# A change to a kernel

A Trainium2 kernel in raw Bass. Each change is traced through the code before it is run; then its result is given, and at the end why.

## The inputs

From the reference program:

~~~python
D_MODEL = 1024
BATCH = 1
SEQ = 256
DEPTH = 2
N_A_LAYERS = DEPTH // 2
N_B_LAYERS = DEPTH - N_A_LAYERS
D_FF = 2816
RWKV_HEAD = 64
RWKV_HEADS = D_MODEL // RWKV_HEAD
LORA_DECAY = 64
LORA_AAA = 64
LORA_GATE = 160
RWKV_LN_EPS = 64e-5
N_SHIFT_MIX = 6
DIFF_HEAD = 64
DIFF_HEADS = D_MODEL // (2 * DIFF_HEAD)
DIFF_V_HEAD = 2 * DIFF_HEAD
Q_BLOCK = 128
NORM_EPS = 1e-6
SUBLN_EPS = 1e-5
DEPTH_2 = 1
CHUNK = 64
HEAD_DIM = 64
RMS_EPS = 1e-6
NEG_INF = -1e30
SWA_Q_HEADS = 8
SWA_KV_HEADS = 2
SWA_GROUP = SWA_Q_HEADS // SWA_KV_HEADS
SWA_WINDOW = 128
SWA_WINDOW_CHUNKS = SWA_WINDOW // CHUNK
SWA_KEYS = (SWA_WINDOW_CHUNKS + 1) * CHUNK
SWA_WIDTH = SWA_Q_HEADS * HEAD_DIM
SWA_KV_WIDTH = SWA_KV_HEADS * HEAD_DIM
SB_HEADS = 8
SB_WIDTH = SB_HEADS * HEAD_DIM
SB_BLOCK = 128
N_BRANCHES = 2
IN_WIDTH = SWA_WIDTH + 2 * SWA_KV_WIDTH + 3 * SB_WIDTH + N_BRANCHES * D_MODEL
PEER_HEADS = 8
PEER_N_KEYS = 128
PEER_N_EXPERTS = PEER_N_KEYS * PEER_N_KEYS
PEER_QUERY_DIM = 256
def setup_inputs(seed=0):
    out = dict(first_inputs(seed))
    for name, value in second_inputs(seed + 1).items():
        if name != "x":
            out[name + "_2"] = value
    return out
def setup_inputs(seed=0):
    import zlib
    import numpy as np
    out = dict(_drawn_inputs(seed))
    spreads = {}
    factors = {'mix_norm': 2.719,
     'rwkv_w1': 4.083,
     'rwkv_w2': 4.118,
     'rwkv_a0': 2.799,
     'rwkv_k_k': 5.094,
     'rwkv_k_a': 4.238,
     'rwkv_ln_g': 4.64,
     'rwkv_ln_b': 3.757,
     'kv_norm': 3.61,
     'k_norm': 4.727,
     'diff_q_norm': 4.956,
     'diff_subln': 5.141,
     'mix_norm_gain_2': 3.862,
     'gate_bias_2': 2.985,
     'swa_q_gain_2': 8.0,
     'swa_k_gain_2': 8.0,
     'swa_sinks_2': 6.143,
     'ffn_norm_gain_2': 15.98}
    for name, (base, spread) in spreads.items():
        noise = np.random.default_rng([zlib.crc32(name.encode()), seed]).standard_normal(out[name].shape)
        drawn = base * np.exp(spread * noise) if base else spread * noise
        out[name] = jnp.asarray(drawn.astype(out[name].dtype))
    for name, factor in factors.items():
        out[name] = (out[name] * factor).astype(out[name].dtype)
    return out
~~~

## The kernel

This version passes the check below. Parts that the changes do not touch are left out, as marked.

~~~python
import math
from contextlib import ExitStack
import numpy as np
import concourse.bass as bass
import concourse.mybir as mybir
from concourse.alu_op_type import AluOpType as ALU
F32 = mybir.dt.float32
F32R = mybir.dt.float32r
U32 = mybir.dt.uint32
BF16 = mybir.dt.bfloat16
ACT = mybir.ActivationFunctionType
AX = mybir.AxisListType
P = 128
T = 256
TB = T // P
D = 1024
KC = D // P
# ... lines 18 to 22 left out
LINE = 16
# ... lines 24 to 26 left out
HD = 64
# ... lines 28 to 46 left out
    out, at = {}, 0
# ... lines 48 to 74 left out
    def mark(self, *keys, by=1):
        self.count += by
        for key in keys:
            self.values[key] = self.count
        return self.semaphore, by
# ... lines 80 to 164 left out
def bank(k, name, emptied, key):
    b = k.bank_order[k.bank_turn % len(k.bank_order)]
    k.bank_turn += 1
    if k.bank_emptied[b]:
        before, at = k.bank_emptied[b]
        k.tensor.wait_ge(*before.at(at))
    k.bank_emptied[b] = (emptied, key)
    k.bank_of[name] = b
    return k.psum[:, b, :]
def banks_in_turn(k):
    at = k.bank_turn % len(k.bank_order)
    return k.bank_order[at:] + k.bank_order[:at]
def keep_running(k, ps, n):
    still = k.ident.bitcast(BF16)
    for _ in range(n):
        k.tensor.matmul(ps[:, 0:2 * P], still[:, 0:P], still, start=True, stop=True)
# ... lines 181 to 195 left out
def feature_major(k, ps, src, ready=None, passed=None):
    n, pair = take(k)
    pair = tuple(t.rearrange("p (k n) -> p k n", k=KC) for t in pair)
    for c in range(KC):
        if ready:
            ready(c)
        ins = products(k, ps, part(pair, EVERY, c, EVERY), part(src, EVERY, c, EVERY), c == 0, c == KC - 1)
        if passed:
            passed(c, ins)
    ins.then_inc(*k.tile_used.mark(n))
    return n
def feature_major_side_by_side(k, ps, both, ready=None):
# ... lines 208 to 214 left out
        ins = k.tensor.matmul(ps, high[:, c, :], both[:, c, :, :], start=(c == 0), stop=(c == KC - 1),
                              skip_group_check=True)
# ... lines 217 to 222 left out
        ps = bank(k, (stage, g), k.features_out, (stage, g))
# ... lines 224 to 228 left out
    at, end = FIRST[stage]
    rows = TILE // width
    for g in range((end - at) * rows // chunks):
        ps = [bank(k, (stage, tb, g), out, (stage, tb, g)) for tb in range(TB)]
# ... lines 233 to 247 left out
def turn(k, ps, src, n=4):
    for c in range(n):
        ins = k.tensor.transpose(ps[:, c * P:(c + 1) * P], src[:, c * P:(c + 1) * P], k.ident)
# ... lines 251 to 254 left out
    after = NORMS[s]
    return k.x_loaded[tb].at("x") if after is None else k.x_updated.at((after, tb, half))
def scalar_norm(k, s, xn, whole, ahead, parts=True):
    scalar = k.scalar
    for tb in range(TB):
        for half in range(2):
# ... lines 261 to 270 left out
        for half in range(2):
# ... lines 272 to 274 left out
def vector_norm(k, s, xn, whole, gain, ahead, parts=True):
# ... lines 276 to 286 left out
    def low(tb, half):
        chunks = slice(4 * half, 4 * half + 4)
        vector.wait_ge(*k.h_high_made.at((s, tb, half)))
        vector.tensor_tensor(k.hT[1][:, chunks, block(tb)], whole[:, chunks, block(tb)],
                             k.hT[0][:, chunks, block(tb)].bitcast(F32), ALU.subtract).then_inc(
                                 *k.h_low_made.mark((s, tb, half)))
    for i, (tb, half) in enumerate(pieces):
        chunks = slice(4 * half, 4 * half + 4)
        vector.wait_ge(*k.x_turned.at((s, tb, half)))
        vector.tensor_tensor(whole[:, chunks, block(tb)],
                             result(k, ("norm", s, tb, half)).rearrange("p (c t) -> p c t", t=P),
                             spread(gain[:, chunks], P), ALU.mult).then_inc(*k.gain_applied.mark((s, tb, half)))
# ... lines 299 to 311 left out
        for half in range(2):
# ... lines 313 to 336 left out
        ps = bank(k, ("x", s, c), k.h_low_made, (s, c))
# ... lines 338 to 342 left out
def scalar_x(k, s, ahead, to=None):
    scalar, to = k.scalar, to or k.hT
# ... lines 345 to 352 left out
    for c in range(KC):
        scalar.wait_ge(*k.x_turned.at((s, c)))
        scalar.activation(to[0][:, c, :], result(k, ("x", s, c))[:, 0:T], ACT.Copy, scale=gain_of(k, s, c)).then_inc(
# ... lines 356 to 358 left out
def vector_x(k, s, ahead, to=None):
    vector, to = k.vector, to or k.hT
    for c in range(KC):
        vector.wait_ge(*k.h_high_made.at((s, c)))
        vector.scalar_tensor_tensor(out=to[1][:, c, :], in0=result(k, ("x", s, c))[:, 0:T], scalar=gain_of(k, s, c),
                                    in1=to[0][:, c, :].bitcast(F32), op0=ALU.mult, op1=ALU.subtract).then_inc(
# ... lines 365 to 384 left out
    ps = bank(k, (s, "root"), k.low_sum_out, (s, "root"))
    k.tensor.wait_ge(*k.root_spread.at((s, "diagonal")))
    k.tensor.matmul(ps[:, 0:T], ones, diagonal, start=True, stop=True).then_inc(*k.x_turned.mark((s, "root")))
def scalar_spread_root(k, s, dst):
    k.scalar.wait_ge(*k.x_turned.at((s, "root")))
    k.scalar.activation(dst, result(k, (s, "root"))[:, 0:T], ACT.Copy).then_inc(*k.low_sum_out.mark((s, "root")))
# ... lines 391 to 399 left out
def vector_add(k, stage, tile):
    vector = k.vector
    for g in range(2):
        split_low(k, tile(g) + SLOTS)
        for tb in range(TB):
            vector.wait_ge(*(k.tile_used.at(tile(g)) if tb else k.bank_summed.at((stage, tb, g))))
# ... lines 406 to 409 left out
def tensor_ffn(k, s):
# ... lines 411 to 414 left out
    def down(f):
# ... lines 416 to 421 left out
        for tb, half in ((0, 0), (1, 0), (0, 1), (1, 1)):
            still = part((r["hidden_high"], r["hidden_low"]), EVERY, f % 3, block(tb))
            ins = products(k, k.psum[:, 2 * tb + half, :], still, part(pair, EVERY, half_of(half)), f == 0, f == FC - 1)
            if f == FC - 1 and (tb, half) != (1, 1):
                ins.then_inc(*k.bank_summed.mark((s, tb, half)))
# ... lines 427 to 437 left out
        for half in range(2):
            k.bank_emptied[2 * tb + half] = (k.x_updated, (s, tb, half))
    use_banks(k, range(8))
def scalar_ffn(k, s):
    scalar, r, base = k.scalar, k.room[s], FIRST[s][0]
    scalar_x(k, s, base + SLOTS)
    for f in range(FC):
# ... lines 445 to 450 left out
        scalar.activation(r["act"][:, f % 3, 1, :], result(k, (s, f, "gate"))[:, T:2 * T], ACT.Copy).then_inc(
# ... lines 452 to 454 left out
        scalar.activation(r["act"][:, f % 3, 0, :], result(k, (s, f, "up"))[:, T:2 * T], ACT.Copy).then_inc(
# ... lines 456 to 464 left out
        scalar.activation(r["hidden_high"][:, f % 3, :], r["act"][:, f % 3, 0, :], ACT.Copy).then_inc(
            *k.hidden_high_made.mark((s, f)))
    split_high(k, base + FFN_TILES - 1 + SLOTS)
def vector_ffn(k, s):
# ... lines 469 to 472 left out
    for f in range(FC):
# ... lines 474 to 493 left out
        vector.tensor_tensor(r["hidden_low"][:, n, :], r["act"][:, n, 0, :], r["hidden_high"][:, n, :].bitcast(F32),
                             ALU.subtract).then_inc(*k.hidden_low_made.mark((s, f)))
    last = base + FFN_TILES - 1
    split_low(k, last + SLOTS - 1)
    for tb, half in ((0, 0), (1, 0), (0, 1), (1, 1)):
        vector.wait_ge(*(k.tile_used.at(last) if (tb, half) == (1, 1) else k.bank_summed.at((s, tb, half))))
# ... lines 500 to 566 left out
MIXED = {1: 0, 3: 1, 4: 0, 5: 2, 0: 1, 2: 0}
def tensor_rwkv(k):
# ... lines 569 to 571 left out
    def mix_ready(n):
        return lambda c: c % 4 or tensor.wait_ge(*k.mix_low_made.at((n, c // 4)))
    other = k.room["rwkv"]["mixed"]
    tensor_features(k, "w_k", other, mix_ready(1), fill=68)
    def low_rank(name, n, weights, width):
        ps = bank(k, name, k.lora_hidden, name)
        tensor.wait_ge(*k.mixed.at((n, 1)))
        for c in range(KC):
            ins = tensor.matmul(ps[0:width, 0:T], weights(c), r["whole"][MIXED[n]][:, c, :], start=(c == 0),
# ... lines 581 to 584 left out
    ps = [bank(k, name, k.lora_hidden, name) for name, _, _ in pair]
    for name, n, _ in pair:
        tensor.wait_ge(*k.mixed.at((n, 1)))
    for c in range(KC):
        for i, (name, n, rows) in enumerate(pair):
            ins = tensor.matmul(ps[i][rows, 0:T], r["w_in"][:, c, rows], r["whole"][MIXED[n]][:, c, :], start=(c == 0),
# ... lines 591 to 596 left out
        ps = [bank(k, (name, c), k.lora_out, (name, c)) for name, _, _ in pair]
# ... lines 598 to 602 left out
    ps = bank(k, "norms", k.key_norm, "largest")
# ... lines 604 to 606 left out
        ins = tensor.matmul(ps[0:HEADS, 0:T], r["sel"][:, c, :], r["square"][:, c * T:(c + 1) * T], start=(c == 0),
                            stop=(c == KC - 1))
# ... lines 609 to 622 left out
    for c in range(0, KC, 2):
        ps = bank(k, ("spread", c), k.key_normed, c)
        for i in range(2):
            ins = tensor.matmul(ps[:, i * T:(i + 1) * T], r["spreading"][:, (c + i) * P:(c + i + 1) * P], r["inverse_norm"],
                                start=True, stop=True)
# ... lines 628 to 635 stand in the diff
                tensor_scan_products(k, tb, "MT", "b_s", "a_s", k.mt_made)
    tensor.wait_ge(*k.scaled.at("k"))
    tensor_scan_products(k, 0, "MAK", "k_s", "a_s", k.masked)
    values = r["whole"][MIXED[2]]
    for g in range(2):
        if g:
            tensor_bonus(k)
        ps = [bank(k, ("w_v", tb, g), k.v_out, ("w_v", tb, g)) for tb in range(TB)]
        for c0 in range(0, KC, 2):
            n, tile = take_whole(k)
            tile = tile.rearrange("p (k n) -> p k n", k=2)
            if c0 % 4 == 0:
                tensor.wait_ge(*k.mixed.at((2, c0 // 4)))
# ... lines 649 to 662 left out
    ps = bank(k, "bonus", k.scaled, "bonus")
# ... lines 664 to 678 left out
def tensor_w_o(k):
    tensor, first = k.tensor, FIRST["w_o"][0]
    early = {}
    def pass_tile(ps, pair, tb, c0):
        for c in range(2):
            if (c0 + c) % 4 == 0:
                tensor.wait_ge(*k.y_low_made.at((tb, (c0 + c) // 4)))
            ins = products(k, ps, part(k.hT, EVERY, c0 + c, block(tb)), part(pair, EVERY, c, EVERY), c0 + c == 0,
                           c0 + c == KC - 1)
        return ins
    for g in range(2):
        ps = [bank(k, ("w_o", tb, g), k.x_updated, ("w_o", tb, g)) for tb in range(TB)]
        for c0 in range(0, KC, 2):
# ... lines 692 to 702 left out
            if c0 + 2 == KC:
                last.then_inc(*k.bank_summed.mark(("w_o", 0, g)))
# ... lines 705 to 708 left out
    ps = bank(k, ("turned y", tb, half), k.y_low_made, (tb, half))
# ... lines 710 to 715 left out
        ps = [bank(k, (kind, tb, 2 * gg + h), taken_out, (kind, tb, 2 * gg + h)) for h in range(2)]
# ... lines 717 to 729 left out
        ps = [bank(k, ("X5", tb, beta), out[tb], ("X5", tb, beta)) for beta in range(2)]
# ... lines 731 to 739 left out
        ps = [bank(k, ("TIT5", tb, beta), out[tb], ("TIT5", tb, beta)) for beta in range(2)]
# ... lines 741 to 760 left out
    for half in range(2):
        ps = bank(k, ("X6", 0, half), out[0], ("X6", 0, half))
# ... lines 763 to 767 left out
    for half in range(2):
        ps = bank(k, ("X6", 1, half), out[1], ("X6", 1, half)), bank(k, ("TIT6", 0, half), out[0], ("TIT6", 0, half))
# ... lines 770 to 776 left out
    for half in range(2):
        ps = bank(k, ("TIT6", 1, half), out[1], ("TIT6", 1, half))
# ... lines 779 to 801 left out
    for half in range(2):
# ... lines 803 to 805 left out
    for half in range(2):
# ... lines 807 to 816 left out
    def add(ps, half, term, first=False, last=False):
# ... lines 818 to 827 left out
        ps = per_head("w", tb, half)
# ... lines 829 to 841 left out
        ps = per_head("y", tb, half)
# ... lines 843 to 852 left out
        ps = bank(k, "state", k.state_made, "S0")
# ... lines 854 to 875 left out
    for half in range(2):
# ... lines 877 to 880 left out
    for half in range(2):
        y(0, half, y_known(0, half))
    for half in range(2):
        w(1, half)
    known = [y_known(1, 0)]
    for half in range(2):
        u(1, half)
    known.append(y_known(1, 1))
    for half in range(2):
        tensor_turn_y(k, 0, half)
    for half in range(2):
        y(1, half, known[half])
def vector_rwkv(k):
# ... lines 894 to 898 left out
    vector.tensor_tensor(dx[:, :, 1:T], h[:, :, 0:T - 1], h[:, :, 1:T], ALU.subtract)
    vector.tensor_scalar(dx[:, :, 0:1], h[:, :, 0:1], -1.0, None, ALU.mult).then_inc(*k.dx_made.mark("dx"))
    vector.wait_ge(*k.dx_made.at("dx"))
    def mix(n, half):
        whole, mu = r["whole"][MIXED[n]], col(k, "mu", n)
        for c in range(4 * half, 4 * half + 4):
            ins = vector.scalar_tensor_tensor(out=whole[:, c, :], in0=dx[:, c, :], scalar=mu[:, c:c + 1], in1=h[:, c, :],
# ... lines 906 to 912 stand in the diff
                             ALU.subtract).then_inc(*k.mix_low_made.mark((n, half)))
    mix(1, 0)
# ... lines 915 to 938 left out
        ins = vector.tensor_tensor_scan(r["sums"][:, cols], r["keep"], r["sig"][:, cols], 0.0, ALU.mult, ALU.add)
# ... lines 940 to 944 left out
    vector.tensor_tensor(blk(r["centred"]), blk(r["sums"]), spread(mid, P), ALU.subtract).then_inc(
        *k.decays.mark("centred"))
    mid_b, end_b = mid.rearrange("p (c b) -> p c b", b=TB), end.rearrange("p (c b) -> p c b", b=TB)
    vector.tensor_tensor(r["carry_scale"], end_b[:, :, 0], mid_b[:, :, 0], ALU.subtract).then_inc(*k.decays.mark("c0"))
# ... lines 949 to 976 left out
        cols, ps = half_of(g), result(k, ("w_r", g))
# ... lines 978 to 1017 left out
def vector_scan(k, substitute):
# ... lines 1019 to 1024 left out
    def copy(key, to, source):
        vector.wait_ge(*k.level_products.at(key))
        vector.tensor_copy(to, source).then_inc(*k.inverted_by_vector.mark(key))
# ... lines 1028 to 1048 left out
    S0, ps = r["S0"], result(k, "state")
# ... lines 1050 to 1054 left out
        half = slice(h * HD, (h + 1) * HD)
# ... lines 1056 to 1064 left out
    for half in range(2):
        vector_y_low(k, 0, half)
    for half in range(2):
# ... lines 1068 to 1076 left out
def vector_centring(k):
# ... lines 1078 to 1085 left out
    vector.tensor_tensor(S0, S0, spread(r["s_mean"], HD), ALU.subtract).then_inc(*done.mark("centred"))
# ... lines 1087 to 1091 left out
def vector_head_norm(k, half):
# ... lines 1093 to 1101 left out
    vector.tensor_tensor(heads, heads, spread(mean, HD), ALU.subtract).then_inc(*done.mark(("centred", 0, half)))
# ... lines 1103 to 1141 left out
def vector_y_low(k, tb, half):
    chunks = slice(4 * half, 4 * half + 4)
    k.vector.wait_ge(*k.y_high_made.at((tb, half)))
    k.vector.tensor_tensor(k.hT[1][:, chunks, block(tb)],
                           result(k, ("turned y", tb, half)).rearrange("p (c t) -> p c t", t=P),
                           k.hT[0][:, chunks, block(tb)].bitcast(F32), ALU.subtract).then_inc(
                               *k.y_low_made.mark((tb, half)))
def scalar_rwkv(k):
    scalar, r = k.scalar, k.room["rwkv"]
    first_k, first_r, first_v = (FIRST[name][0] for name in ("w_k", "w_r", "w_v"))
    scalar_norm(k, "rwkv", r["xn"], r["h"], first_k + SLOTS, parts=False)
    def hidden(name, dst, rows, func):
# ... lines 1154 to 1160 stand in the diff
            *k.mix_high_made.mark((n, half)))
    def evac_k(g):
        split_high(k, first_k + 2 * g + 1 + SLOTS)
        scalar.wait_ge(*k.tile_used.at(first_k + 2 * g + 1))
        ps = result(k, ("w_k", g))
        scalar.activation(r["kT"][:, 2 * g:2 * g + 2, :], ps.rearrange("p (c t) -> p c t", t=T), ACT.Copy)
# ... lines 1167 to 1178 left out
    for half in range(2):
# ... lines 1180 to 1183 left out
    hidden("lora_a", r["hidden_a"], slice(64, P), ACT.Copy)
# ... lines 1185 to 1189 left out
    for half in range(2):
# ... lines 1191 to 1201 left out
        ins = scalar.activation(r["rate"][:, c * T:(c + 1) * T], r["aT"][:, c, :], ACT.Identity,
                                scale=col(k, "k_a")[:, c:c + 1], bias=r["one_less_k_a"][:, c:c + 1])
    ins.then_inc(*k.decayed.mark("rate"))
    scalar.wait_ge(*k.decays.at("centred"))
    scalar.wait_ge(*k.mixed.at((2, 1)))
    scalar.activation(r["first"], r["mid"], ACT.Exp, scale=DECAY)
    scalar.activation(r["p_in"], r["centred"], ACT.Exp, scale=-DECAY).then_inc(*k.decayed.mark("in"))
    for tb in range(TB):
        for g in range(2):
            scalar.wait_ge(*k.lora_used.at(("g", tb, g)))
            scalar.activation(r["g_tok"][:, tb, half_of(g)], result(k, ("g", tb, g)), ACT.Copy).then_inc(
# ... lines 1213 to 1219 left out
    for tb in range(TB):
        for g in range(4):
            scalar.wait_ge(*k.scan_products.at(("MT", tb, g // 2)))
            scalar.activation(r["MT"][:, four(g, tb), :], result(k, ("MT", tb, g)).rearrange("p (h t) -> p h t", t=P),
                              ACT.Copy).then_inc(*k.mt_made.mark(("MT", tb, g)))
# ... lines 1225 to 1229 left out
        ins = scalar.activation(r["diagonal"][rows, :, :], r["MT"][rows, :, rows], ACT.Copy)
    ins.then_inc(*k.mt_made.mark("diagonal"))
    for g in range(2):
        scalar.wait_ge(*k.tile_used.at(first_v + 4 * g + 3))
        for tb in range(TB):
            scalar.activation(r["v_tok"][:, tb, half_of(g)], result(k, ("w_v", tb, g)), ACT.Copy).then_inc(
# ... lines 1236 to 1254 left out
def scalar_y_high(k, tb, half):
    k.scalar.wait_ge(*k.y_turned.at((tb, half)))
    k.scalar.activation(k.hT[0][:, 4 * half:4 * half + 4, block(tb)], result(k, ("turned y", tb, half)).rearrange(
        "p (c t) -> p c t", t=P), ACT.Copy).then_inc(*k.y_high_made.mark((tb, half)))
def scalar_scan(k):
    scalar, r = k.scalar, k.room["rwkv"]
    def per_head(name, tb, half, dst):
        scalar.wait_ge(*k.per_head_done.at((name, tb, half)))
        scalar.activation(dst[:, half_of(half)], result(k, (name, tb, half)), ACT.Copy).then_inc(
            *k.per_head_out.mark((name, tb, half)))
    def copy(key, to, source):
        scalar.wait_ge(*k.level_products.at(key))
        scalar.activation(to, source, ACT.Copy).then_inc(*k.inverted_by_scalar.mark(key))
    steps = take_out_inverses(k, 0, copy)
    next(steps)
    for half in range(2):
        per_head("w", 0, half, r["wbuf"])
    next(steps)
    for name, dst in (("b", r["b_tok"]), ("k", r["k_tok"])):
        for i in range(2):
            scalar.wait_ge(*k.tokens_turned.at(name + str(i)))
            scalar.activation(dst[:, half_of(i)], result(k, ("tok", name, i)), ACT.Copy).then_inc(
# ... lines 1277 to 1279 left out
    for half in range(2):
        per_head("u", 0, half, r["ubuf"])
    split_high(k, FIRST["w_o"][0] + SLOTS)
    for half in range(2):
        per_head("y", 0, half, r["y"])
    for half in range(2):
        per_head("w", 1, half, r["wbuf"])
    for half in range(2):
        scalar_head_squares(k, 0, half)
    for half in range(2):
        per_head("u", 1, half, r["ubuf"])
    for half in range(2):
        scalar_y_high(k, 0, half)
    for half in range(2):
        scalar_head_squares(k, 1, half)
    for half in range(2):
# ... lines 1296 to 1321 left out
        for half in range(2):
# ... lines 1323 to 1359 left out
    r.update(whole=fm(scratch[:, 0, :]), xn=tm(scratch[:, 1, :]), k_tok=tm(scratch[:, 2, :]), square=scratch[:, 0, 0:BANK],
             kT=fm(shared[:, 0, :]), v_tok=tm(shared[:, 1, :]))
# ... lines 1362 to 1373 left out
def scalar_kv(k):
    scalar, r, first = k.scalar, k.room["kv"], FIRST["w_kv"][0]
    scalar_x(k, "kv", first + SLOTS)
    for g in range(4):
# ... lines 1378 to 1380 left out
        for tb in range(TB):
            dst = (r["k_tok"] if g < 2 else r["v_tok"])[:, tb, half_of(g % 2)]
            scalar.wait_ge(*root_known(k, "kv", tb))
            scalar.activation(dst, result(k, ("w_kv", tb, g)), ACT.Copy, scale=root(k, tb)).then_inc(
# ... lines 1385 to 1420 left out
def diff_rooms(k):
    r = k.room["diff"]
    u = lambda i: r["arena"][:, i, :]
    r.update(whole=fm(u(0)), xn=tm(u(1)), q_tok=tm(u(1)), o_tok=tm(u(1)), square=u(2)[:, 0:BANK], qT=fm(u(4)),
# ... lines 1425 to 1445 left out
def tensor_diff(k):
# ... lines 1447 to 1450 left out
    def query_tile(i, ps):
# ... lines 1452 to 1454 left out
        for tb in range(TB):
            for c in range(c0, c0 + 2):
                if tb == 0 and g == 0:
                    tensor.wait_ge(*k.h_low_made.at(("diff", c)))
                ins = products(k, ps[tb], part(k.hT, EVERY, c, block(tb)), part(pair, EVERY, c - c0, EVERY), c == 0,
                               c == KC - 1)
            if tb == 0 and c0 + 2 == KC:
                ins.then_inc(*k.bank_summed.mark(("diff_w_q", tb, g)))
# ... lines 1463 to 1470 left out
    def scores(n):
        h, qb = DIFF_UNITS[n]
# ... lines 1473 to 1478 stand in the diff
            tensor.matmul(ps[m][:, 0:keys], r["slopes"][:, h, :], r["distance"][:, T - keys:T], start=True, stop=False)
        if h % 4 == 0 and qb == 0:
# ... lines 1481 to 1486 left out
    def turn_weights(n):
        h, qb = DIFF_UNITS[n]
        weights = r["work"](n)[:, 2 * T:2 * T + (qb + 1) * P]
        ps = bank(k, ("turned", n), k.turned_out, n)
        tensor.wait_ge(*k.weights_made.at(n))
        turn(k, ps, weights, qb + 1).then_inc(*k.weights_turned.mark(n))
    def values(n):
        h, qb = DIFF_UNITS[n]
        ps = bank(k, ("values", n), k.attended, n)
        tensor.wait_ge(*k.turned_out.at(n))
# ... lines 1497 to 1505 left out
    def out_tile(i, ps):
# ... lines 1507 to 1509 left out
        for tb in range(TB):
            if c0 % 4 == 0:
                tensor.wait_ge(*k.out_low_made.at((tb, c0 // 4)))
            for c in range(2):
                ins = products(k, ps[g][tb], part(k.hT, EVERY, c0 + c, block(tb)), part(pair, EVERY, c, EVERY), c0 + c == 0,
                               c0 + c == KC - 1)
            if tb == 0 and c0 + 2 == KC:
                ins.then_inc(*k.bank_summed.mark(("diff_w_o", tb, g)))
        ins.then_inc(*k.tile_used.mark(n))
    ps = query_banks(0)
    for i in range(4):
        query_tile(i, ps)
    ps = query_banks(1)
# ... lines 1523 to 1556 left out
def scalar_diff(k):
    scalar, r, first = k.scalar, k.room["diff"], FIRST["diff_w_q"][0]
    scalar_x(k, "diff", first + SLOTS)
    def copy_queries(g):
        for tb in range(TB):
            if tb == 0:
                scalar.wait_ge(*k.bank_summed.at(("diff_w_q", tb, g)))
# ... lines 1564 to 1566 left out
            scalar.activation(r["piece"](tb, g), result(k, ("diff_w_q", tb, g)), ACT.Copy, scale=root(k, tb)).then_inc(
# ... lines 1568 to 1580 left out
    def turned(n):
        h, qb = DIFF_UNITS[n]
        scalar.wait_ge(*k.weights_turned.at(n))
        scalar.activation(r["turned"](n)[:, 0:(qb + 1) * P], result(k, ("turned", n))[:, 0:(qb + 1) * P], ACT.Copy).then_inc(
# ... lines 1585 to 1590 left out
    def out_high(half):
        for tb in range(TB):
            scalar.wait_ge(*k.out_turned.at((tb, half)))
            scalar.activation(k.hT[0][:, 4 * half:4 * half + 4, block(tb)], result(k, ("out", tb, half)).rearrange(
                "p (c t) -> p c t", t=P), ACT.Copy, scale=r["subln"]).then_inc(*k.out_high_made.mark((tb, half)))
# ... lines 1596 to 1617 left out
def vector_diff(k):
# ... lines 1619 to 1623 left out
        ins = vector.tensor_scalar(r["slopes"][:, h, :], k.ident, 2.0 ** (-8.0 * (h + 1) / DH), None, ALU.mult)
# ... lines 1625 to 1650 left out
    vector.tensor_tensor(r["neg_lam"], r["sums"][:, 1:2], r["sums"][:, 0:1], ALU.subtract).then_inc(*done.mark())
    vector.wait_ge(*done.now())
    vector.tensor_scalar(r["neg_lam"], r["neg_lam"], LAM_INIT, None, ALU.subtract).then_inc(*done.mark("lam"))
# ... lines 1654 to 1675 left out
    def out_norm(half, blocks=range(TB)):
# ... lines 1677 to 1680 left out
    def out_scale(half, blocks=range(TB)):
# ... lines 1682 to 1684 left out
    def out_low(half):
        chunks = slice(4 * half, 4 * half + 4)
        for tb in range(TB):
            vector.wait_ge(*k.out_high_made.at((tb, half)))
            vector.scalar_tensor_tensor(out=k.hT[1][:, chunks, block(tb)],
                                        in0=result(k, ("out", tb, half)).rearrange("p (c t) -> p c t", t=P),
                                        scalar=r["subln"], in1=k.hT[0][:, chunks, block(tb)].bitcast(F32), op0=ALU.mult,
                                        op1=ALU.subtract).then_inc(*k.out_low_made.mark((tb, half)))
# ... lines 1693 to 1727 left out
    for half in range(2):
# ... lines 1729 to 1734 left out
    r.update(window=m[:, 0:3 * P], before=m[:, 3 * P:6 * P], before_neg=m[:, 6 * P:9 * P], bias=u(0), sinks=k.small[:, 16:24],
             ones=u(9)[:, 0:P], diagonal=u(9)[:, P:P + T], root=u(9)[:, P + T:P + 2 * T], q_a=tm(u(1))[:, :, 0:BANK],
             kv_a=u(2)[:, 0:2 * T].rearrange("p (b c) -> p b c", b=TB),
             k_dup=u(2)[:, 2 * T:4 * T].rearrange("p (b g d i) -> p b g d i", b=TB, g=2, d=2),
             qbT=fm(u(3))[:, 0:4, :], kbT=fm(u(3))[:, 4:8, :], v_b=u(4)[:, 0:D].rearrange("p (b c) -> p b c", b=TB),
             gates=[u(5), u(6)], qaT=fm(u(7))[:, 0:4, :], kaT=fm(u(7))[:, 4:6, :], square=u(8)[:, 0:BANK],
# ... lines 1741 to 1771 left out
def tensor_mix2(k):
    tensor, r = k.tensor, k.room["mix2"]
    tensor_x(k, "mix2")
    tensor_tokens(k, "in_q_a", k.hT, k.tokens_copied, x_by_token(k, "mix2"))
    tensor_tokens(k, "in_kv_a", k.hT, k.tokens_copied, width=T)
    tensor_spread_root(k, "mix2", r["ones"], r["diagonal"])
    first = FIRST["in_qk_b"][0]
    for g in range(4):
        ps = bank(k, ("in_qk_b", g), k.features_out if g < 2 else k.ka_made, ("in_qk_b", g))
        feature_major(k, ps[:, 0:T], k.hT)
        feature_major(k, ps[:, T:2 * T], k.hT)
# ... lines 1783 to 1791 left out
    tensor_tokens(k, "in_v_b", k.hT, k.tokens_copied)
    for b in range(2):
        before, key = k.bank_emptied[b]
# ... lines 1795 to 1801 left out
    def scores(n):
        c, qb, stick = MIX2_UNITS[n]
        keys = (qb + 1) * P
        qT, kT, chunk = (r["qbT"], r["kbT"], c) if stick else (r["qaT"], r["kaT"], c // 2)
        ps = [bank(k, ("scores2", n, h), k.scores_out, (2, n, h)) for h in range(2)]
        for h in range(2):
            rows = slice(h * HD, (h + 1) * HD)
            ins = tensor.matmul(ps[h][:, 0:keys], qT[rows, c, block(qb)], kT[rows, chunk, 0:keys], start=True, stop=True)
        ins.then_inc(*k.scores_done.mark((2, n)))
# ... lines 1811 to 1818 stand in the diff
        blocks = qb + 1
        v = r["v_b"] if stick else r["kv_a"]
        ps = bank(k, ("values2", n), k.attended, (2, n))
        tensor.wait_ge(*(k.turned_out if stick else k.window_turned_out).at((2, n)))
        for h in range(2):
            head = 2 * c + h
            at = head * HD if stick else P + head // 4 * HD
# ... lines 1826 to 1830 left out
    def gate(i):
# ... lines 1832 to 1834 left out
        for tb in range(TB):
            if c0 == 0 and g:
                tensor.wait_ge(*k.gates_biased.at((tb, g - 1)))
            for c in range(2):
                ins = products(k, k.psum[:, tb, :], part(k.hT, EVERY, c0 + c, block(tb)), part(pair, EVERY, c, EVERY),
# ... lines 1840 to 1842 left out
    last_stick, last_window = (max(n for n in range(units) if MIX2_UNITS[n][2] == stick) for stick in (True, False))
# ... lines 1844 to 1850 left out
    for step in range(units + 4):
        for late in (6, 5, 4, 3):
# ... lines 1853 to 1855 left out
            stick = MIX2_UNITS[n][2]
            if late == (5 if stick else 4):
                values(n)
            if late == (4 if stick else 3):
# ... lines 1860 to 1873 left out
    for half in range(2):
        for tb in range(TB):
            ps = bank(k, ("merged", tb, half), k.merged_low_made, (tb, half))
            tensor.wait_ge(*k.merged_made.at(("whole", tb, half)))
# ... lines 1878 to 1882 left out
def scalar_mix2(k):
# ... lines 1884 to 1886 left out
    def copied(stage, dst, width=BANK):
# ... lines 1888 to 1890 left out
        for tb in range(TB):
            scalar.wait_ge(*root_known(k, "mix2", tb))
            scalar.activation(dst[:, tb, :], result(k, (stage, tb, 0))[:, 0:width], ACT.Copy, scale=root(k, tb)).then_inc(
# ... lines 1894 to 1898 left out
    for g in range(2):
# ... lines 1900 to 1902 left out
        scalar.activation(r["qbT"][:, 2 * g:2 * g + 2, :], src, ACT.Copy, scale=HD ** -0.5).then_inc(
# ... lines 1904 to 1927 left out
    def turned(n):
        keys = 2 * (MIX2_UNITS[n][1] + 1) * P
        scalar.wait_ge(*k.weights_turned.at((2, n)))
        scalar.activation(r["turned"](n)[:, 0:keys], result(k, ("turned2", n))[:, 0:keys], ACT.Copy).then_inc(
            *k.turned_out.mark((2, n)))
    def take_out(n):
        c, qb, stick = MIX2_UNITS[n]
        scalar.wait_ge(*k.values_done.at((2, n)))
        to, ps = r["yb" if stick else "ya"][:, qb, 2 * c * HD:(2 * c + 2) * HD], result(k, ("values2", n))[:, 0:P]
        if stick:
            scalar.activation(to, ps, ACT.Copy).then_inc(*k.attended.mark((2, n)))
# ... lines 1939 to 1948 left out
    def turned_high(to, name, done, key, made):
        scalar.wait_ge(*done.at(key))
        scalar.activation(to, result(k, name).rearrange("p (c t) -> p c t", t=P), ACT.Copy).then_inc(*made.mark(key))
# ... lines 1952 to 1956 left out
    for step in range(units + 5):
        for late in (6, 5, 4, 3, 2):
# ... lines 1959 to 1961 left out
            stick = MIX2_UNITS[n][2]
# ... lines 1963 to 1986 left out
    for half in range(2):
# ... lines 1988 to 1992 left out
def vector_mix2(k):
# ... lines 1994 to 2036 left out
    def scored_window(n):
        c, qb, stick = MIX2_UNITS[n]
# ... lines 2039 to 2072 left out
    def weigh_stick(n):
        c, qb, stick = MIX2_UNITS[n]
# ... lines 2075 to 2077 left out
        vector.scalar_tensor_tensor(out=lb, in0=z, scalar=0.0, in1=e, op0=ALU.min, op1=ALU.subtract).then_inc(*done.mark())
        vector.wait_ge(*done.now())
        vector.tensor_tensor(keep, lb, z, ALU.subtract).then_inc(*done.mark())
# ... lines 2081 to 2085 left out
        vector.tensor_tensor(lb, lb, pre, ALU.subtract).then_inc(*done.mark(n))
    def turned(n):
        keys = 2 * (MIX2_UNITS[n][1] + 1) * P
        vector.wait_ge(*k.weights_turned.at((2, n)))
        vector.tensor_copy(r["turned"](n)[:, 0:keys], result(k, ("turned2", n))[:, 0:keys]).then_inc(
# ... lines 2091 to 2097 left out
    def turned_low(pair, name, high, made, key):
        vector.wait_ge(*high.at(key))
        vector.tensor_tensor(pair[1], result(k, name).rearrange("p (c t) -> p c t", t=P), pair[0].bitcast(F32),
                             ALU.subtract).then_inc(*made.mark(key))
# ... lines 2102 to 2106 left out
    for step in range(units + 4):
        if step in BIASED_STEPS[0:3]:
            biased(BIASED_STEPS.index(step))
        for late in (6, 5, 4, 3, 2, 1):
# ... lines 2111 to 2113 left out
            stick = MIX2_UNITS[n][2]
# ... lines 2115 to 2129 left out
    for name, i in (("up_sb", 0), ("up_swa", 1)):
        for g in range(2):
            last = FIRST[name][0] + 2 * g + 1
            split_low(k, last + SLOTS)
            for tb in range(TB):
                to, gate = r["merged"][:, tb, half_of(g)], r["gates"][tb][:, half_of(2 - 2 * i + g)]
                vector.wait_ge(*k.tile_used.at(last))
                vector.wait_ge(*k.gates_made.at((tb, 2 - 2 * i + g)))
                if i:
# ... lines 2139 to 2141 left out
                    vector.tensor_tensor(to, to, r["part"][2 * g + tb], ALU.add).then_inc(*k.merged_made.mark(("whole", tb, g)))
                else:
                    vector.tensor_tensor(to, result(k, (name, tb, g)), gate, ALU.mult).then_inc(
                        *k.merged_made.mark((name, tb, g)))
    split_low(k, FIRST["w_out"][0] + SLOTS - 1)
    for half in range(2):
# ... lines 2148 to 2170 left out
    r.update(unit=unit, whole=fm(unit(2)), ones=unit(3)[:, 0:P], diagonal=unit(3)[:, P:P + T], root=unit(3)[:, P + T:P + 2 * T],
             keys=unit(7).rearrange("p (s k) -> p s k", k=KEYS),
             qT=active[:, 8 * 8:8 * 10, :], score=[unit(12 + tb).rearrange("p (s k) -> p s k", k=KEYS) for tb in range(TB)],
             numbers=r["numbers"][:, :].rearrange("p (k t) -> p k t", t=LOT),
             pair_numbers=k.unread[:, 0:2 * KEYS].rearrange("p (k t) -> p k t", t=2),
             few_numbers=k.unread[:, 2 * KEYS:2 * KEYS + TOP])
# ... lines 2177 to 2221 left out
def tensor_peer(k):
# ... lines 2223 to 2225 left out
    def normed(c):
        if c % 4 == 0:
            tensor.wait_ge(*k.h_low_made.at(("peer", "normed", c // 4)))
# ... lines 2229 to 2255 left out
    def beside(step):
# ... lines 2257 to 2262 left out
            if step == PICKS_AT + PICK_STEPS * tb + PICK_STEPS - 2:
                turn_picks(tb)
# ... lines 2265 to 2272 stand in the diff
        for i in range(2):
            feature_major(k, ps[:, i * T:(i + 1) * T], r["first"], x_by_feature(k, "peer") if step == 0 else None)
            beside(step)
            step += 1
# ... lines 2277 to 2283 stand in the diff
    for tb in range(TB):
        for half in range(2):
            bank(k, ("values", tb, half), k.x_updated, ("peer", tb, half))
    for pair in range(PAIRS):
        for i in range(2):
# ... lines 2289 to 2291 left out
            for tb in range(TB):
                still = part(k.hT, EVERY, 2 * (pair % 3) + i, block(tb))
                for half in range(2):
                    ins = products(k, result(k, ("values", tb, half)), still, part(w, EVERY, half_of(half)),
                                   pair == 0 and i == 0, pair == PAIRS - 1 and i == 1)
                    if pair == PAIRS - 1 and i == 1 and (tb, half) != (1, 1):
                        ins.then_inc(*k.bank_summed.mark(("peer", tb, half)))
            ins.then_inc(*k.tile_used.mark(n))
def scalar_peer(k):
    scalar, r = k.scalar, k.room["peer"]
    base, u, v = (FIRST[name][0] for name in ("peer_q", "peer_u", "peer_v"))
    scalar_x(k, "peer", base + SLOTS, r["first"])
# ... lines 2304 to 2310 stand in the diff
        for tb in range(TB):
            scalar.wait_ge(*root_known(k, "peer", tb))
            ins = scalar.activation(r["score"][tb][:, 2 * h:2 * h + 2, :], result(k, ("expert_scores", h))[
                :, tb * T:(tb + 1) * T].rearrange("p (s k) -> p s k", k=KEYS), ACT.Copy, scale=root(k, tb))
# ... lines 2315 to 2330 left out
    def out(g):
        if g < PH:
            scalar.wait_ge(*k.tile_used.at(base + 2 * g + 1))
            scalar.activation(r["qT"][:, 2 * g:2 * g + 2, :], result(k, ("peer_q", g)).rearrange("p (c t) -> p c t", t=T),
                              ACT.Copy).then_inc(*k.features_out.mark(("peer_q", g)))
        else:
# ... lines 2337 to 2339 left out
            if g == 0:
                scalar.wait_ge(*k.h_low_made.at(("peer", "normed", 1)))
# ... lines 2342 to 2348 left out
    def keep(q):
        scalar.wait_ge(*k.weighed.at(q))
        scalar.activation(r["active"][:, active_by(q):KEYS, lot_of(q)], result(k, ("lot", q)).rearrange(
            "p (t j) -> p j t", t=LOT)[:, active_by(q):KEYS, :], ACT.Copy).then_inc(*k.weights_kept.mark(q))
    def part_high(pair):
        if pair >= 3:
            scalar.wait_ge(*k.tile_used.at(v + 2 * (pair - 3) + 1))
        else:
            scalar.wait_ge(*k.bank_summed.at(("chunks", pair)))
        chunks = slice(2 * (pair % 3), 2 * (pair % 3) + 2)
# ... lines 2359 to 2361 left out
        scalar.activation(k.hT[0][:, chunks, :], r["active"][:, 2 * pair:2 * pair + 2, :], ACT.Copy).then_inc(
# ... lines 2363 to 2377 left out
def vector_peer(k):
# ... lines 2379 to 2382 left out
    def four_chunks(half, of):
        return of[:, 4 * half:4 * half + 4, :]
    def joined(half):
        vector.wait_ge(*k.h_low_made.at(("peer", KC - 1)))
        vector.tensor_tensor(four_chunks(half, r["whole"]), four_chunks(half, r["first"][0]).bitcast(F32),
                             four_chunks(half, r["first"][1]).bitcast(F32), ALU.add).then_inc(
                                 *k.gain_applied.mark(("peer", "joined", half)))
    def normed(half):
        vector.wait_ge(*k.low_sum_out.at(("peer", "root")))
        vector.wait_ge(*k.gain_applied.at(("peer", "joined", half)))
        vector.tensor_tensor(four_chunks(half, r["whole"]), four_chunks(half, r["whole"]), across(r["root"], 4),
# ... lines 2394 to 2401 stand in the diff
            if n:
                vector.wait_ge(*done.now())
            for values, spare, top, index in jobs:
# ... lines 2405 to 2423 left out
    def pick(tb, step):
# ... lines 2425 to 2462 left out
        elif step == 16:
            vector.tensor_tensor(w["gate"], w["best"], w["best"][:, :, 0:1].to_broadcast([P, PH, TOP]),
                                 ALU.subtract).then_inc(*done.mark(("shifted", tb)))
# ... lines 2466 to 2473 left out
        elif step == 19:
# ... lines 2475 to 2480 left out
            vector.tensor_tensor(rest, gate, part_of[0], ALU.subtract).then_inc(*k.picked_made.mark())
# ... lines 2482 to 2549 left out
    def part_low(pair):
        chunks = slice(2 * (pair % 3), 2 * (pair % 3) + 2)
        vector.wait_ge(*k.part_high_made.at(pair))
        vector.tensor_tensor(k.hT[1][:, chunks, :], r["active"][:, 2 * pair:2 * pair + 2, :],
                             k.hT[0][:, chunks, :].bitcast(F32), ALU.subtract).then_inc(*k.part_low_made.mark(pair))
# ... lines 2555 to 2564 left out
    for tb in range(TB):
        for half in range(2):
            xs = k.x[:, tb, half_of(half)]
            vector.wait_ge(*(k.tile_used.at(N_TILES - 1) if (tb, half) == (1, 1) else k.bank_summed.at(("peer", tb, half))))
# ... lines 2569 to 2642 left out
def rooms(k, nc):
    def room(s, keep=None, **sizes):
        stack = keep or ExitStack()
        for name, (shape, dtype) in sizes.items():
            k.room.setdefault(s, {})[name] = stack.enter_context(nc.sbuf_tensor(f"{s}_{name}", shape, dtype))
        return stack
    ffn = dict(ones=([P, P], F32), diagonal=([P, T], F32), root=([P, T], F32), act=([P, 3, 2, T], F32), hidden_high=([P, 3, T], F32R), hidden_low=([P, 3, T], F32R))
# ... lines 2650 to 2655 stand in the diff
    room("rwkv", late=([P, 2, UNIT], F32)).close()
    whole.close()
    room("ffn01", **ffn).close()
# ... lines 2659 to 2663 left out
    room("ffn11", **ffn).close()
    room("mix2", under_yb=([P, 3, UNIT], F32), yb_split=([P, 2, 4, T], F32R), under_ya=([P, 3, UNIT], F32),
         ya_split=([P, 2, 4, T], F32R)).close()
# ... lines 2667 to 2672 stand in the diff
    room("peer", active=([P, KEYS, T], F32), onehot=([P, 2, 1 + PARTS, LOT * KEYS], BF16), j_hot=([P, LOT * KEYS], BF16)).close()
    whole.close()
    rwkv_rooms(k), kv_rooms(k), diff_rooms(k), mix2_rooms(k), peer_rooms(k)
def program(nc, A, out, stack, tables):
# ... lines 2677 to 2679 left out
    sb = lambda name, shape, dtype=F32: stack.enter_context(nc.sbuf_tensor(name, shape, dtype))
    def signal(name):
        return Signal(stack.enter_context(nc.semaphore(name)), tables.setdefault(name, {}))
    k.x = sb("x", [P, TB, D])
# ... lines 2684 to 2691 stand in the diff
    k.cols = sb("cols", [P, -(-N_COLS // LINE) * LINE])[:, 0:N_COLS]
    k.ident = sb("ident", [P, P])[:, :]
    k.small = sb("small", [P, 256])
    k.unread = sb("unread", [P, BANK], BF16)
    k.minus_half = sb("minus_half", [P, 16])[:, :]
    k.psum = stack.enter_context(nc.psum_tensor("psum", [P, 8, BANK], F32))
# ... lines 2698 to 2715 left out
    k.bank_summed = signal("bank_summed")
# ... lines 2717 to 2733 left out
    k.mixed = signal("mixed")
# ... lines 2735 to 2931 left out
~~~

## The check

Each version is built for the chip and then run in the instruction-level simulator with its race detector on. The run must end, and the outputs must be finite and agree with the reference within bounds. A version can fail by a data race, a semaphore race, a deadlock, NaN or inf, wrong values, a read of memory that it has not written, or a refusal by the build. The simulator fills memory that was never written with NaN and refuses most reads of bytes that still belong to an earlier tile.

## Change 1, to the kernel above

~~~diff
--- before.py
+++ after.py
@@ -628,8 +628,8 @@
         ins.then_inc(*k.norms_spread.mark(c))
     for g in range(4):
         ps = bank(k, ("w_r", g), k.scaled, ("r", g))
-        feature_major(k, ps[:, 0:T], k.hT, mix_ready(0) if g == 0 else None)
-        feature_major(k, ps[:, T:2 * T], k.hT)
+        feature_major(k, ps[:, 0:T], k.hT_ahead, mix_ready(0) if g == 0 else None)
+        feature_major(k, ps[:, T:2 * T], k.hT_ahead)
         if g == 1:
             tensor.wait_ge(*k.scaled.at("b"))
             for tb in range(TB):
@@ -906,7 +906,7 @@
                                               op0=ALU.mult, op1=ALU.add)
         ins.then_inc(*k.mixed.mark((n, half)))
     def mix_low(n, half):
-        to = (r["mixed"], k.hT)[n == 0]
+        to = (r["mixed"], k.hT_ahead)[n == 0]
         chunks = slice(4 * half, 4 * half + 4)
         vector.wait_ge(*k.mix_high_made.at((n, half)))
         vector.tensor_tensor(to[1][:, chunks, :], r["whole"][MIXED[n]][:, chunks, :], to[0][:, chunks, :].bitcast(F32),
@@ -1154,7 +1154,7 @@
         scalar.wait_ge(*k.lora_done.at(name))
         scalar.activation(dst, result(k, name)[rows, 0:T], func).then_inc(*k.lora_hidden.mark(name))
     def mix_high(n, half):
-        to = (r["mixed"], k.hT)[n == 0]
+        to = (r["mixed"], k.hT_ahead)[n == 0]
         chunks = slice(4 * half, 4 * half + 4)
         scalar.wait_ge(*k.mixed.at((n, half)))
         scalar.activation(to[0][:, chunks, :], r["whole"][MIXED[n]][:, chunks, :], ACT.Copy).then_inc(
@@ -1473,6 +1473,7 @@
         keys = (qb + 1) * P
         ps = [bank(k, ("scores", n, m), k.softened, n) for m in range(2)]
         if n == 0:
+            keep_running(k, ps[0], 16)
             tensor.wait_ge(*k.keys_made.at((1, 1)))
             tensor.wait_ge(*k.distance_made.at("slopes"))
         for m in range(2):
@@ -1811,8 +1812,9 @@
     def turn_weights(n):
         c, qb, stick = MIX2_UNITS[n]
         area = r["work"](n)[:, 4 * T:6 * T] if stick else r["work"](n)[:, 0:2 * T]
+        ps = bank(k, ("turned2", n), k.turned_out if stick else k.window_turned_out, (2, n))
+        keep_running(k, ps, 36 if n == 0 else 0)
         tensor.wait_ge(*(k.stick_made.at(n) if stick else k.softened.at((2, n))))
-        ps = bank(k, ("turned2", n), k.turned_out if stick else k.window_turned_out, (2, n))
         turn(k, ps, area, 2 * (qb + 1)).then_inc(*k.weights_turned.mark((2, n)))
     def values(n):
         c, qb, stick = MIX2_UNITS[n]
@@ -2265,8 +2267,8 @@
         if 0 <= step - FIRST_WEIGHED - 2 < LOTS:
             lot(step - FIRST_WEIGHED - 2)
     def chunks_passed(c, ins):
-        if c in (1, 3, 5):
-            ins.then_inc(*k.bank_summed.mark(("chunks", c // 2)))
+        if c in (2, 4, 6):
+            ins.then_inc(*k.bank_summed.mark(("chunks", c // 2 - 1)))
     step = 0
     for g in range(PH):
         ps = bank(k, ("peer_q", g), k.features_out, ("peer_q", g))
@@ -2277,7 +2279,7 @@
     for g in range(PAIRS):
         ps = bank(k, ("peer_u", g), k.weighed if waiting(g) else k.activated, ("pair", g))
         for i in range(2):
-            feature_major(k, ps[:, i * T:(i + 1) * T], k.hT, normed if (g, i) == (0, 0) else None,
+            feature_major(k, ps[:, i * T:(i + 1) * T], k.hT_ahead, normed if (g, i) == (0, 0) else None,
                           chunks_passed if (g, i) == (PAIRS - 1, 1) else None)
             beside(step)
             step += 1
@@ -2304,7 +2306,7 @@
     def normed_high(half):
         chunks = slice(4 * half, 4 * half + 4)
         scalar.wait_ge(*k.gain_applied.at(("peer", half)))
-        scalar.activation(k.hT[0][:, chunks, :], r["whole"][:, chunks, :], ACT.Copy).then_inc(
+        scalar.activation(k.hT_ahead[0][:, chunks, :], r["whole"][:, chunks, :], ACT.Copy).then_inc(
             *k.h_high_made.mark(("peer", "normed", half)))
     def scores(h):
         scalar.wait_ge(*k.expert_scores_done.at(h))
@@ -2394,8 +2396,8 @@
                              ALU.mult).then_inc(*k.gain_applied.mark(("peer", half)))
     def normed_low(half):
         vector.wait_ge(*k.h_high_made.at(("peer", "normed", half)))
-        vector.tensor_tensor(four_chunks(half, k.hT[1]), four_chunks(half, r["whole"]),
-                             four_chunks(half, k.hT[0]).bitcast(F32), ALU.subtract).then_inc(
+        vector.tensor_tensor(four_chunks(half, k.hT_ahead[1]), four_chunks(half, r["whole"]),
+                             four_chunks(half, k.hT_ahead[0]).bitcast(F32), ALU.subtract).then_inc(
                                  *k.h_low_made.mark(("peer", "normed", half)))
     def top_sixteen(jobs, steps, done):
         for n in steps:
@@ -2650,6 +2652,7 @@
     room("ffn00", **ffn).close()
     whole = room("rwkv", arena=([P, 15, UNIT], F32), masks=([P, 3 * P], F32), scratch=([P, 256], F32))
     early = ExitStack()
+    early.enter_context(nc.sbuf_tensor("rwkv_line", [P, LINE], F32))
     k.room["rwkv"]["mixed"] = tuple(early.enter_context(nc.sbuf_tensor(f"rwkv_mixed_{n}", [P, KC, T], F32R))
                                     for n in ("high", "low"))
     early.close()
@@ -2667,6 +2670,7 @@
     room("mix2", arena=([P, 15, UNIT], F32), masks=([P, 9 * P], F32)).close()
     whole = room("peer", picked=([P, 2 + PARTS, T], BF16), numbers=([P, KEYS * LOT], BF16))
     early = ExitStack()
+    early.enter_context(nc.sbuf_tensor("peer_line", [P, LINE], F32))
     k.room["peer"]["first"] = tuple(early.enter_context(nc.sbuf_tensor(f"peer_first_{n}", [P, KC, T], F32R))
                                     for n in ("high", "low"))
     early.close()
@@ -2684,8 +2688,10 @@
     k.room = {"rwkv": {}}
     with nc.sbuf_tensor("rwkv_spare", [P, 2, UNIT], F32) as spare:
         k.room["rwkv"]["spare"] = spare
-    k.h_both = sb("hT", [P, KC, 2, T], F32R)
+    room_of_h = sb("hT", [P, LINE + 2 * KC * T], F32R)
+    ahead, k.h_both = (room_of_h[:, at:at + 2 * KC * T].rearrange("p (c n t) -> p c n t", n=2, t=T) for at in (0, LINE))
     k.hT = (k.h_both[:, :, 0, :], k.h_both[:, :, 1, :])
+    k.hT_ahead = (ahead[:, :, 0, :], ahead[:, :, 1, :])
     k.raw = sb("raw_tiles", [P, RAW_SLOTS, TILE])
     k.high = sb("tile_high", [P, SLOTS, TILE], F32R)
     k.low = sb("tile_low", [P, SLOTS, TILE], F32R)
~~~

### Trace

1. Hunks in order.
   - `tensor_rwkv`: `w_r` reads `k.hT_ahead` in place of `k.hT`.
   - `mix_low` and `mix_high`: for n == 0 they write `k.hT_ahead`.
   - `tensor_diff.scores`: 16 `keep_running` matmuls into `ps[0]` at n == 0.
   - `tensor_mix2.turn_weights`: `bank` moves above the wait, and 36 `keep_running` matmuls are added at n == 0.
   - `chunks_passed`: marks move from c = 1, 3, 5 to c = 2, 4, 6.
   - `peer_u`, `normed_high`, `normed_low`: they use `k.hT_ahead`.
   - `rooms`: `rwkv_line` goes before `rwkv_mixed_*`, and `peer_line` before `peer_first_*`, each 16 F32 per partition.
   - `program`: `hT` becomes a flat room of 16 + 4096 elements holding two overlapping views.

2. The two views in numbers. `2 * KC * T` = 4096. `ahead` starts at 0 and `h_both` at 16. Chunk c of `hT_ahead` covers [512c, 512c+512), high first and low 256 later. Chunk c of `hT` covers [512c+16, 512c+528). The end of `hT` chunk 7 is 4112, which equals the room, so nothing runs out of bounds. Both views keep dtype F32R and P partitions. The start moves by 64 bytes, a multiple of the 4-byte element, so the alignment rule in the Trainium skill's SBUF page is met.

3. Does any `hT_ahead` byte go unwritten before its read? In rwkv, `mix_high(0, half)` writes the high part of four chunks, and `mix_low(0, half)` reads it after `k.mix_high_made.at((n, half))` and writes the low part. `w_r` runs `mix_ready(0)`, which waits `mix_low_made` at c = 0 and c = 4. Every byte of the first pass is covered, and the later passes follow on the same engine. In peer, `normed(c)` does the same with `h_low_made.at(("peer", "normed", c // 4))`. This closes.

4. Does a later `hT` write overtake the `w_r` reads? `scalar_y_high` waits `y_turned`, marked by TensorE well after `w_r`. The Trainium skill's TensorE page states that matmuls complete in program order, so the `w_r` reads have ended. `vector_y_low` then waits `y_high_made`. Closed for `w_r`.

5. `rwkv_spare` is released just before `hT` is made, so on a stack it shares the first 4096 elements, now those of `ahead`. Could the 16-element shift of `hT` hit something of the spare that is still live? A block-0 write of `scalar_y_high` now covers, in each 256-element row, elements 16 to 143 instead of 0 to 127. Whether anything of the spare still lives at elements 128 to 143 lies in omitted lines. The point stays undecided and carries no verdict.

6. `scores` in diff: `ps = [bank(...)]` has already waited for both banks, and `keep_running(k, ps[0], 16)` writes columns 0 to 255 with start and stop set. The real products into `ps[m]` then begin with `start=True`. TensorE follows TensorE here, and the reader waits for a later mark. `k.ident.bitcast(BF16)` gives 256 BF16 columns, so `still[:, 0:P]` and `still` are [128, 128] and [128, 256], both legal. Closed.

7. `turn_weights`: moving `bank` up swaps two waits on one queue. Neither the bank's previous reader nor `stick_made.at(n)` needs an instruction between them. For n > 0 the loop has zero trips. For n = 0 the 36 matmuls write a bank already emptied, and `turn` overwrites it before `weights_turned` is marked. The bank order is unchanged, since no other `bank` call falls between the old and new places. Closed.

8. `chunks_passed`: `part_high(pair)` for pairs 0, 1, 2 writes `hT` chunks 0–1, 2–3, 4–5, that is [16, 1040), [1040, 2064), [2064, 3088). `hT_ahead` chunks 2, 4 and 6 start at 1024, 2048 and 3072, so each write enters the first 16 elements of the next chunk. The marks at c = 2, 4, 6 have keys c // 2 − 1 = 0, 1, 2 and cover those reads. For pair ≥ 3, the tile waits come later still. `part_low` follows `part_high_made`. The last mark, c = 6, is a different instruction from the c = 7 one carrying `tile_used`. This closes.

9. `rwkv_line`: `rwkv_mixed` now covers [16, 4112) from the point where `late` later starts, and `late` is `[P, 2, UNIT]`. `UNIT` is 2048, from `fm(u(0))` with KC chunks of T. `arena`, `masks` and `scratch` are held in `whole` under it, so the 16 extra elements lie past `late`, in free space. The growth is 64 bytes. Closed.

10. `peer_line`: `active` is `[P, KEYS, T]`, and it is allocated after `early.close()`, so on a stack it starts where `peer_line` started. `first` high then covers [16, 2064) of that area and `first` low [2064, 4112). Before, the pair ended at 4096. What stands at 4096? `whole=fm(unit(2))`, and `qT=active[:, 8 * 8:8 * 10, :]` with units viewed as 16 rows of KEYS gives 2048 elements a unit. Unit 2 would thus be [4096, 6144). The definition of `unit` is left out, but every printed use agrees with this step.

11. The overlap is [4096, 4112): `first[1]` chunk 7, columns 240 to 255, against `whole` chunk 0, columns 0 to 15. Who touches both? `joined(half)` writes `whole`, waiting only on `vector.wait_ge(*k.h_low_made.at(("peer", KC - 1)))`. That says `first` is written, not that it has been read. `joined(0)` writes chunks 0 to 3 of `whole` and so replaces those 16 columns.

12. The readers of the same bytes: `feature_major(k, ps[:, i * T:(i + 1) * T], r["first"], ...)` reads chunk 7 of the low part in each of the 16 `peer_q` passes. Step 0 waits through `x_by_feature`; later passes have no such wait. Nothing printed makes VectorE wait for the end of `peer_q`. `normed` of `peer_u` needs the normed chunks immediately after `peer_q`, so `joined` belongs beside these passes. `joined(1)` also reads `first[1]` chunk 7, and if it runs after `joined(0)` its data is spoiled too.

13. Does an allocator that grows downwards save it? Then the shifted pair would spill into the unit below, `score[1]` at unit 13, with its own timing. The `ahead` view at offset 0 and units 0 and 1 unnamed in the printed lines fit upward growth better. This is the remaining doubt.

14. Ranking. The rwkv, mix2, diff and `chunks_passed` edits close, apart from the omitted spare layout. The likeliest fault is the peer room: a VectorE write of `whole` into bytes of `first` low that TensorE still reads with no wait between them. The race detector should meet this before the values are compared, so the forecast is a data race; the open points are the omitted definition of `unit` and the order of allocation.

Verdict before the run: it fails with a data race (chance of passing: 27 in 100).

### Result

The version failed with a data race.

~~~text
RaceCondition: Single-core race (core 0)
WRITE(peer_active) without proper synchronization with prior op READ(peer_first_low) which is PE instruction #6864, but this WRITE is only synchronized with PE instructions through #6817.
Prior Instruction I-9575 :  PE Matmult out=[dt.float32@psum_set+2304:[[4096, 128], [1, 256]]] in=[dt.float32r@peer_first_low_set+1792:[[2048, 128], [1, 256]], dt.float32r@tile_high_set+1920:[[3072, 128], [1, 128]]] start_tensor_calc=False stop_tensor_calc=False tile_size=(128, 128) tile_position=(0, 0) 
Current Instruction I-23191 : DVE TensorTensor wait:S[h_low_made]>=64 out=[dt.float32@peer_active_set+4096:[[32768, 128], [1, 1024]]] in=[dt.float32@peer_first_high_set:[[2048, 128], [1, 1024]], dt.float32@peer_first_low_set:[[2048, 128], [1, 1024]]] op=AluOpType.add  update:S[gain_applied]++1
~~~

## Trying a fix

Steps 11 and 12 found it. PE #6864 reads `peer_first_low` from 1792: elements 3856 to 4111 of the area. `joined(0)` writes `peer_active` from 4096, synchronized only through PE #6817. `peer_line` caused the overlap, so `first` must again end at 4096.

~~~diff
--- before.py
+++ after.py
@@ -2671,5 +2671,4 @@
     whole = room("peer", picked=([P, 2 + PARTS, T], BF16), numbers=([P, KEYS * LOT], BF16))
     early = ExitStack()
-    early.enter_context(nc.sbuf_tensor("peer_line", [P, LINE], F32))
     k.room["peer"]["first"] = tuple(early.enter_context(nc.sbuf_tensor(f"peer_first_{n}", [P, KC, T], F32R))
                                     for n in ("high", "low"))
~~~

Without `peer_line`, `first` covers [0, 4096) of the area and `whole` starts at 4096, as in the passing kernel. Nothing grows. `rwkv_line`, both views of `hT` and the other edits stay. The remaining risk is a later fault in `peer_u` or the `part_high` writes, which the race hid; the marks at c = 2, 4 and 6 cover the bytes that each part overwrites, so passing is likely. Chance of passing: 92 in 100.

The patched version passed the check.

The run bears out the layout cause and shows no second fault behind the race that the check can see; the patched version was not run on a chip. The patch cures the fault, since the shared bytes are gone, and adds no wait. It gives up `peer_line`, and with it the 64-byte shift of `first` within the peer room. The other hunks passed together; no run tested one alone.

## Why change 1 failed

The deciding rule, from the code and the message: where two tensors share bytes, a write of those bytes through the new one must be ordered after the last reads of them through the old one, on another engine by a wait or a chain of waits. A wait on the old tensor's producer alone does not supply that order.

Before the change the layout protected these lines: the low part of `first` ended where `whole=fm(unit(2))` starts, so `joined(0)` needed no such wait.

A chip could meet the fault too (not run): the Trainium skill's overview says that engines synchronize only through semaphores, so a `peer_q` pass could read columns that `joined(0)` has already replaced.

The trace in hindsight. Steps 10 to 12 decided it, and they hold. Step 8 is false in one detail: `part_high` writes only `k.hT[0]`, the high halves, so it does not fill [16, 1040) and does not enter the next even chunk of `hT_ahead`. It is `part_low`, writing the low half of `hT` chunk 1 at [784, 1040), and likewise chunks 3 and 5, that enters those first 16 elements. Since `part_low` waits for `part_high_made`, step 8's closing holds.

Step 10 rested on the left-out definition of `unit`; the write's place in the message bears it out. Step 13's doubt about downward growth is settled by the reported overlap. Step 5's open question about `rwkv_spare`, and the closings in steps 6, 7 and 9, concern lines that stand in the patched version, and the check did not object to them there.

To carry over. When a small tensor is put in front of others in a scope whose memory a later tensor reuses, recompute where each shifted tensor ends. For any later view it now touches, check that the write is ordered after the old tensor's last reads, not only after its producer.
